# A change to a kernel

A Trainium2 kernel in Tile. Each change is traced through the code before it is run; then its result is given, and at the end why.

## The inputs

From the reference program:

~~~python
D_MODEL = 1024
BATCH = 1
SEQ = 256
DEPTH = 1
D_MIX = D_MODEL
N_MIXERS = 4
GROUP_W = D_MIX // N_MIXERS
HEAD_DIM = 64
N_HEADS_GROUP = GROUP_W // HEAD_DIM
QK_SCALE = HEAD_DIM ** -0.5
POOL_WINDOWS = (2, 4, 8, 16)
POOL_CH = GROUP_W // len(POOL_WINDOWS)
MAX_WINDOW = 16
RWKV_DECAY_LORA = 64
RWKV_A_LORA = 64
RWKV_GATE_LORA = 128
RWKV_COLS = 3 * GROUP_W + RWKV_DECAY_LORA + RWKV_A_LORA + RWKV_GATE_LORA
RWKV_GN_EPS = 64e-5
GLA_GATE_LORA = 16
GLA_GATE_TAU = 16.0
GLA_COLS = 4 * GROUP_W + GLA_GATE_LORA
CHUNK = 64
D_IN = GROUP_W + 4 * GROUP_W + RWKV_COLS + GLA_COLS
D_FF = 2816
NORM_EPS = 1e-6
GATE_FLOOR = 1e-30
DEPTH_2 = 2
GRID_W = 64
NA_HEADS = 16
NA_HEAD_DIM = D_MODEL // NA_HEADS
NA_WIN_H = 8
NA_WIN_W = 16
MLA_HEADS = 16
MLA_Q_LORA = D_MODEL // 4
MLA_KV_LORA = D_MODEL // 8
MLA_NOPE = 64
MLA_ROPE = 32
MLA_V = 64
ROPE_THETA = 10000.0
Q_BLOCK = 128
FFN_DIM = 2816
N_EXPERTS = 8
TOP_K = 2
EXPERT_DIM = 1792
_drawn_inputs = setup_inputs
def setup_inputs(seed=0):
    out = dict(first_inputs(seed))
    for name, value in second_inputs(seed + 1).items():
        if name != "x":
            out[name + "_2"] = value
    return out
def setup_inputs(seed=0):
    import zlib
    import numpy as np
    out = dict(_drawn_inputs(seed))
    spreads = {}
    factors = {'pool_b': 6.183,
     'rwkv_k_k': 3.78,
     'rwkv_ln_b': 8.0,
     'na_rpb_2': 4.934,
     'mla_q_norm_2': 8.0,
     'mla_kv_norm_2': 8.0,
     'final_norm_2': 5.563}
    for name, (base, spread) in spreads.items():
        noise = np.random.default_rng([zlib.crc32(name.encode()), seed]).standard_normal(out[name].shape)
        drawn = base * np.exp(spread * noise) if base else spread * noise
        out[name] = __import__('jax').numpy.asarray(drawn.astype(out[name].dtype))
    for name, factor in factors.items():
        out[name] = (out[name] * factor).astype(out[name].dtype)
    return out
~~~

## The kernel

This version passes the check below. Parts that the changes do not touch are left out, as marked.

~~~python
import math
from contextlib import ExitStack
import concourse.bass as bass
import concourse.tile as tile
from concourse import mybir
from concourse._compat import with_exitstack
F32 = mybir.dt.float32
F16 = mybir.dt.float16
I32 = mybir.dt.int32
AF = mybir.ActivationFunctionType
OP = mybir.AluOpType
AX = mybir.AxisListType
PSUM = bass.MemoryType.PSUM
P = 128
D = 1024
T = 256
NC8 = D // P
FF = 2816
WS = 256.0
AS = 32.0
DES = 1.0 / (WS * AS)
# ... lines 22 to 41 left out
class Kern:
    def __init__(self, ctx, tc, A, out, stop=None, start=None):
        self.start = start
        self.ctx, self.tc, self.nc, self.A, self.out, self.stop = ctx, tc, tc.nc, A, out, stop
        nc = self.nc
        pool = lambda name, bufs, **kw: ctx.enter_context(tc.tile_pool(name=name, bufs=bufs, **kw))
        self.cst = pool("cst", 1)
        self.stg = pool("stg", 6)
        self.whl = pool("whl", 3)
        self.act = pool("act", 1)
        self.wk = pool("wk", 2)
        self.pa = pool("pa", 4, space=PSUM)
        self.pm = pool("pm", 1, space=PSUM)
        self.npm = 0
        self.full = 0.0
        self.clock, self.events, self.tight, self.last = 0.0, [], False, None
        self.held, self.nhold = None, 0
# ... lines 59 to 64 stand in the diff
        self.par = self.cst.tile([P, NPAR], F32, name="par")
        self.idf = self.cst.tile([P, P], F32, name="idf")
        nc.sync.dma_start(self.xT[:, :, 0:P], A["xT"][:, :, 0:P])
        nc.sync.dma_start(self.idf, A["ident"])
        nc.sync.dma_start(self.par, A["params"])
        nc.sync.dma_start(self.xT[:, :, P:T], A["xT"][:, :, P:T])
        self.ones = self.cst.tile([P, 1], F32, name="ones")
        nc.vector.memset(self.ones, 1.0)
        self.mhalf = self.cst.tile([P, 1], F32, name="mhalf")
        nc.vector.memset(self.mhalf, -0.5)
    def col(self, name, j=0, n=1):
        c = PCOL[name] + j
        return self.par[:, c:c + n]
    BUFS = {"r2": 18, "r4": 3, "e4": 3, "h4": 4, "m4": 8, "q2": 6, "SI": 1}
    def slot(self, tag, shape, name, dt=F32):
        return self.act.tile(shape, dt, tag=tag, name=self.uid(name), bufs=self.BUFS[tag])
    def r2(self, shape, name, dt=F32):
        return self.slot("r2", shape, name, dt)
    def r4(self, shape, name, dt=F32):
        return self.slot("r4", shape, name, dt)
    def e4(self, shape, name, dt=F32):
        return self.slot("e4", shape, name, dt)
# ... lines 87 to 90 left out
    def q2t(self, shape, name, dt=F32):
        return self.slot("q2", shape, name, dt)
    def section(self):
        self.sec.close()
        self.loc = self.sec.enter_context(self.tc.tile_pool(name=self.uid("loc"), bufs=1))
    def ps(self, shape, name, dt=F32, tag=None):
        if tag is None:
            tag = ("mm", "m1", "mm", "m2")[self.npm % 4]
            self.npm += 1
        return self.pm.tile(shape, dt, tag=tag, name=self.uid(name), bufs=2 if tag == "mm" else 1)
    def uid(self, s):
        self.n += 1
        return f"{s}{self.n}"
    def stage(self):
# ... lines 105 to 107 left out
        return self.stg.tile([P, 1024], F32, tag="stg", name=self.uid("stg"))
    def wcols(self, ap, cols=2048, k=NC8, place=None, parts=None, step=512):
        nc = self.nc
        stages = []
        for c in range(0, cols, 1024):
            s = self.stage()
            nc.sync.dma_start(s[:, :min(1024, cols - c)], ap[:, c:min(cols, c + 1024)])
            stages.append(s)
        if place is None:
            hi, lo = [[self.whl.tile([P, 2048], F16, tag=n, name=self.uid("w" + n))] for n in ("hi", "lo")]
        elif place in ("r2", "q2"):
            hi, lo = [[self.slot(place, [P, 1024], "w" + n, F16) for _ in range(2)] for n in ("hi", "lo")]
        else:
            hi, lo = [[self.slot(g, [P, 2048], "w" + n, F16)] for g, n in zip(place.split() * 2, ("hi", "lo"))]
        def convert(c):
            e = min(cols, c + step)
            i, o = divmod(c, 2048 // len(hi))
            h, l = hi[i][:, o:o + e - c], lo[i][:, o:o + e - c]
            s = stages[c // 1024][:, c % 1024:c % 1024 + e - c]
            self.after(nc.scalar.activation(h, s, AF.Copy, scale=WS), 0)
            self.after(nc.vector.scalar_tensor_tensor(l, s, WS, h, op0=OP.mult, op1=OP.subtract), 1)
        w = [Chunks([t[:, :cols // len(a)].rearrange("p (k f) -> p k f", k=k // len(a)) for t in a]) for a in (hi, lo)]
        if parts is not None:
            parts.extend(lambda c=c: convert(c) for c in range(0, cols, step))
            return w
        for c in range(0, cols, step):
            convert(c)
        self.nhold -= 1
        return w
    def mm3(self, out, w, x, first, last, skip=False):
        mm = self.mm
        mm(out, w[0], x[0], start=first, stop=False, skip_group_check=skip)
        mm(out, w[1], x[0], start=False, stop=False, skip_group_check=skip)
        mm(out, w[0], x[1], start=False, stop=last, skip_group_check=skip)
        self.tick()
    def mm3n(self, out, x, w, first, last):
        self.mm(out, x[0], w[0], start=first, stop=False)
        self.mm(out, x[0], w[1], start=False, stop=False)
        self.mm(out, x[1], w[0], start=False, stop=last)
        self.tick()
    def mm(self, out, a, b, **kw):
        self.pe(self.nc.tensor.matmul(out, a, b, **kw), a, b, 1 if a.dtype == F16 else 4 if out.shape[0] > 64 else 2.5)
    def tr(self, out, a, ident):
        self.pe(self.nc.tensor.transpose(out, a, ident), a, a, 1 if a.dtype == F16 else 4)
    def pe(self, i, a, b, passes):
# ... lines 153 to 155 left out
        if self.tight and self.last is not None:
            self.order(i.ins, self.last)
        self.last = i.ins
    def weave(self, chains, fill):
        self.tight, self.last = True, None
        past = []
        at = {c: self.clock for c in chains}
# ... lines 163 to 169 left out
        while at:
            c = next((c for c in chains if c in at and at[c] <= self.clock), None)
            past.append((self.clock, self.full))
# ... lines 173 to 195 left out
    def order(self, i, before):
        self.tc.add_manual_dep(i, before.name, mybir.DependencyInfo(mybir.DependencyClass.NoSync, mybir.DependencyReason.DATA),
                               reason="order")
# ... lines 199 to 215 left out
    def small(self, n, name):
        return self.wk.tile([P, n], F32, tag="sm%d" % n, name=self.uid(name), bufs=10)
# ... lines 218 to 222 left out
        V, k = self.nc.vector, self.RK
# ... lines 224 to 234 left out
    def squares(self, x, nch, t, weights=None):
        nc = self.nc
        st = min(2, nch)
        tot = wtd = None
        for c in range(0, nch, st):
            sq = self.wk.tile([P, st, P], F32, tag="tA", name=self.uid("sq"), bufs=4)
            nc.scalar.activation(sq, x[:, c:c + st, t * P:(t + 1) * P], AF.Square)
            for i in range(st if weights is not None else 0):
                w = weights[:, c + i:c + i + 1]
                if wtd is None:
                    wtd = self.wk.tile([P, P], F32, tag="tB", name=self.uid("wtd"), bufs=3)
# ... lines 246 to 252 left out
        if st == 2:
            nc.vector.tensor_tensor(tot[:, 0, :], tot[:, 0, :], tot[:, 1, :], op=OP.add)
        return tot[:, 0, :], wtd
    def bcast(self, col, bank=None):
        pb = self.bank(bank)
        self.tr(pb[:, 0:P], col.to_broadcast([P, P]), self.idf)
        return pb[:, 0:P]
    def bank(self, acc):
        return self.pa.tile([P, 512], F32, tag="acc", name=self.uid("psn")) if acc else self.ps([P, 512], "psn", tag="m2")
    def rstd(self, x, nch, dim, t, then, acc=False):
        tot, _ = self.squares(x, nch, t)
# ... lines 264 to 272 left out
    def split(self, hi, lo, x, pb, gcols, scols, t, nch=NC8):
        nc = self.nc
        ts = slice(t * P, (t + 1) * P)
        ys = self.r4([P, NC8, P], "ny")
        V = nc.vector
        for c in range(0, nch, 2):
            if scols is not None:
                V.tensor_tensor(ys[:, c:c + 2, :], x[:, c:c + 2, ts], pb.unsqueeze(1).to_broadcast([P, 2, P]), op=OP.mult)
            for c in range(c, min(c + 2, nch)):
                y, h, g = ys[:, c, :], hi[:, c, ts], gcols[:, c:c + 1]
                if scols is None:
                    v = V.scalar_tensor_tensor(y, pb, g, x[:, c, ts], op0=OP.mult, op1=OP.mult)
                    a = nc.scalar.activation(h, y, AF.Copy)
                else:
                    s = scols[:, c:c + 1]
                    if c % 8 < 2:
                        a = nc.scalar.activation(h, y, AF.Identity, scale=g, bias=s)
                        a = nc.scalar.activation(y, y, AF.Identity, scale=g, bias=s)
                    else:
                        v = V.tensor_scalar(y, y, g, s, op0=OP.mult, op1=OP.add)
                        a = nc.scalar.activation(h, y, AF.Copy)
# ... lines 294 to 297 left out
    def norm_split(self, x, gcols, scols=None):
        h = []
        def half(t):
# ... lines 301 to 303 left out
        return h, half
    def norm_split2(self, x, g0, g1, scols):
        V, G = self.nc.vector, self.nc.gpsimd
        h = []
        g01, g0q = [self.small(8, n) for n in ("g01", "g0q")]
        def half(t):
# ... lines 310 to 315 left out
            def mean():
# ... lines 317 to 323 left out
                r2 = self.rsqrt(v2)
                r1 = self.rsqrt(v1)
                self.later(self.LAT[1] + 0.4, lambda: spread(r1, r2))
            def spread(r1, r2):
                self.split(h[0], h[1], x, self.bcast(r2), g01, scols, t)
# ... lines 329 to 332 left out
        return h, half
    def scaled_cols(self, name, n, f):
        t = self.cst.tile([P, n], F32, name=self.uid("sc"))
        self.nc.vector.tensor_scalar(t, self.col(name, 0, n), f, None, op0=OP.mult)
        return t
    def update(self, x, acc, gate, t, tail):
        ts = slice(t * P, (t + 1) * P)
        if isinstance(gate, float):
            for o in range(0, NC8, 2):
                self.nc.vector.scalar_tensor_tensor(x[:, o:o + 2, ts], acc[o // 2][:, :, ts], gate * DES, x[:, o:o + 2, ts],
                                                    op0=OP.mult, op1=OP.add)
        else:
            for o in range(NC8):
                self.nc.vector.scalar_tensor_tensor(x[:, o, ts], acc[o // 2][:, o % 2, ts], gate[:, o:o + 1], x[:, o, ts],
                                                    op0=OP.mult, op1=OP.add)
        if tail:
            self.flush()
            tail(t)
# ... lines 351 to 355 left out
                self.mm(out, *f(k, 1, 0), start=False, stop=False, skip_group_check=True)
                self.tick()
        for k in range(nk):
            for out, f, start in groups:
                self.mm(out, *f(k, 0, 1), start=False, stop=k == nk - 1, skip_group_check=True)
            self.tick()
    def proj_pairs(self, h, ws):
        ps = [self.ps([P, 2, T], "pj", tag="mm") for _ in ws]
        for t in range(2):
            self.ready(t)
            ts = slice(t * P, (t + 1) * P)
# ... lines 367 to 373 stand in the diff
        al = [self.r2([P, 4, T], "al", F16) for _ in range((nf + 3) // 4)]
        acc = [self.pa.tile([P, 2, T], F32, tag="acc", name=self.uid("acc")) for _ in range(4)]
        wd = {}
        nu = [len(pre)]
        def unit(ap, k=NC8):
            nu[0] += 1
            return self.wcols(ap, k=k, place="m4" if nu[0] <= 2 or nu[0] > nf // 2 * 3 - 4 or nu[0] % 2 == 0 else None)
        def down(d, ts):
            if d not in wd:
                wd[d] = unit(w_out[d], 2)
            w = wd[d]
            for o in range(NC8):
                for k in range(2):
                    kk = 2 * d + k
                    self.mm3(acc[o // 2][:, o % 2, ts], [a[:, k, o * P:(o + 1) * P] for a in w],
                             (ah[kk // 4][:, kk % 4, ts], al[kk // 4][:, kk % 4, ts]),
                             kk == 0 and o % 2 == 0, kk == nf - 1, skip=True)
        first = self.proj_pairs(h, [unit(w_in[f]) if f >= len(pre) else pre[f] for f in range(2)])
        for f in range(nf):
            ps = first[f] if f < 2 else self.proj_pair(h, unit(w_in[f]))
            sl = self.wk.tile([P, T], F32, tag="tA", name=self.uid("sl"), bufs=4)
            self.silu = nc.scalar.activation(sl, ps[:, 0, :], AF.Silu, scale=DES)
            a = self.wk.tile([P, T], F32, tag="tB", name=self.uid("aa"), bufs=3)
            nc.vector.scalar_tensor_tensor(a, ps[:, 1, :], DES * AS, sl, op0=OP.mult, op1=OP.mult)
# ... lines 398 to 403 stand in the diff
                for u in ada[(f - 9) * len(ada) // (nf - 9):(f - 8) * len(ada) // (nf - 9)]:
                    self.ada_unit(u)
            if f % 2 == 1 and f >= 5 and (f - 5) // 2 < nf // 2 - 3:
                down((f - 5) // 2, slice(0, T))
        for t in range(2):
            for d in range(nf // 2 - 3, nf // 2):
                down(d, slice(t * P, (t + 1) * P))
            self.update(x, acc, gate, t, tail)
        return x
    def consts_mixer(self):
        nc, A = self.nc, self.A
# ... lines 415 to 423 left out
        self.wl = self.loc.tile([P, 256], F32, name="wl")
# ... lines 425 to 428 left out
        self.pw = self.loc.tile([P, 2, P], F32, name="pw")
# ... lines 430 to 433 left out
    def _ld(self, name, shape, ap, dt, eng):
        t = self.loc.tile(shape, dt, name=name)
        eng.dma_start(t, ap)
        return t
    def cols(self, n, name):
        return self.loc.tile([P, n], F32, name=self.uid(name))
    def small_rstd(self, ps, n, scale, eps):
        v = self.small(n, "v")
        self.nc.vector.tensor_scalar(v, ps, scale, eps, op0=OP.mult, op1=OP.add)
        return self.rsqrt1(v, n)
    def mixer(self, x, h, w_in, w_out, tail=None):
        nc, A, act, wk = self.nc, self.A, self.act, self.wk
        mm = self.mm
        V, S, G = nc.vector, nc.scalar, nc.gpsimd
        TT, STT = V.tensor_tensor, V.scalar_tensor_tensor
        pmt = self.ps
        pmm = lambda shape, n: self.ps(shape, n, tag="mm")
        pat = lambda shape, n: self.pa.tile(shape, F32, tag="acc", name=self.uid(n))
        r2, m4 = self.r2, self.m4
        e4 = self.e4
        q2 = self.q2t
        tt = lambda shape, n, bufs=2: wk.tile(shape, F32, tag=n, name=self.uid(n), bufs=bufs)
# ... lines 456 to 459 left out
        def proj_pair(u):
            w = self.wcols(w_in[u])
            ps = pmt([P, 2, T], "pj")
            for j in range(2):
                projT(w, j * P, P, ps[:, j, :])
            return ps
        def projN(u):
            w = self.wcols(w_in[u])
# ... lines 468 to 475 left out
        def yout(j, y):
            S.activation(yh[:, j:j + 2, :], y, AF.Copy)
            G.tensor_tensor(yl[:, j:j + 2, :], y, yh[:, j:j + 2, :], op=OP.subtract)
        KAP = math.exp(-0.5)
        rw = [None] * 4
        first = dict(zip((3, 1), self.proj_pairs(h, [self.wcols(w_in[5 + q]) for q in (3, 1)])))
        for q in (3, 1, 0, 2):
            ps = first[q] if q in first else proj_pair(5 + q)
            pr = q2([P, 2, T], "pr")
            S.activation(pr, ps, AF.Copy, scale=DES)
            d = r2([P, 2, T], "d2")
            TT(d[:, :, 1:], pr[:, :, :T - 1], pr[:, :, 1:], op=OP.subtract)
            V.tensor_scalar(d[:, :, 0:1], pr[:, :, 0:1], -1.0, None, op0=OP.mult)
            for j in range(2):
                STT(d[:, j, :], d[:, j, :], self.col("rwkv_mu", 2 * q + j), pr[:, j, :], op0=OP.mult, op1=OP.add)
# ... lines 491 to 494 left out
        sg, av, gr = r2([P, 2, T], "sg"), r2([P, 2, T], "av"), r2([P, 2, T], "gr")
# ... lines 496 to 500 left out
        for j in range(2):
            S.activation(sg[:, j, :], psw[:, j, :], AF.Sigmoid, bias=self.col("rwkv_w0", j))
            S.activation(av[:, j, :], psa[:, j, :], AF.Sigmoid, bias=self.col("rwkv_a0", j))
        S.activation(gr, psg, AF.Copy)
        fl = lambda a: a.rearrange("p j t -> p (j t)")
        cw = r2([P, 2, T], "cw")
        V.tensor_tensor_scan(fl(cw), self.cmask, fl(sg), 0.0, op0=OP.mult, op1=OP.add)
        cm, ce = r2([P, 2, T], "cm"), r2([P, 2, T], "ce")
        TT(cm, cw, sg, op=OP.subtract)
        ch = lambda a: a.rearrange("p j (c t) -> p (j c) t", t=64)
        TT(ch(ce), ch(cw)[:, :, 63:64].to_broadcast([P, 8, 64]), ch(cw), op=OP.subtract)
        Dp = r2([P, 2, T], "Dp")
        Di, Dm, De = cw, cm, ce
        S.activation(Dp, cw, AF.Exp, scale=-KAP)
        S.activation(Di, cw, AF.Exp, scale=KAP)
        S.activation(Dm, cm, AF.Exp, scale=-KAP)
        S.activation(De, ce, AF.Exp, scale=-KAP)
        kr = r2([P, 2, T], "kr")
        ks = r2([P, 2, T], "ks")
# ... lines 520 to 556 left out
        G.tensor_tensor(Kp, kv, De, op=OP.mult)
        G.tensor_tensor(Qp, ka, De, op=OP.mult)
# ... lines 559 to 568 left out
        V.tensor_reduce(mv, pv, axis=AX.X, op=OP.add)
        V.tensor_scalar(mv, mv, 1.0 / 64, None, op0=OP.mult)
        TT(Vn, pv, mv.unsqueeze(2).to_broadcast([P, 8, 64]), op=OP.subtract)
# ... lines 572 to 605 left out
        def inverse():
            for l in range(1, 6):
# ... lines 608 to 611 left out
                for cp in range(2):
# ... lines 613 to 617 left out
                    xs.append(wk.tile([P, 4, 64], F32, tag="tB", name=self.uid("xs"), bufs=3))
# ... lines 619 to 631 left out
        ps = proj_pair(0)
# ... lines 633 to 640 left out
        G.tensor_tensor(sh(s2, 0), sh(pp, 0), sh(pp, 1), op=OP.add)
        G.tensor_tensor(sh(s4_, 0), sh(s2, 0), sh(s2, 2), op=OP.add)
# ... lines 643 to 651 left out
        G.tensor_tensor(wn, wn, sh(pp, 0), op=OP.subtract)
# ... lines 653 to 655 left out
        ps = pmt([P, T], "pga")
# ... lines 657 to 661 left out
        ps = pmt([P, 2, T], "pz")
# ... lines 663 to 668 left out
        S.activation(ab, ab, AF.Exp, scale=-1.0)
        S.activation(ab, ab, AF.Ln, bias=self.ones)
        TT(mn, mn, ab, op=OP.subtract)
        V.tensor_scalar(g4[:, 2:4, :], mn, 1.0 / 16, None, op0=OP.mult)
        ps = proj_pair(2)
# ... lines 674 to 682 left out
        S.activation(fg, ps, AF.Sigmoid, scale=DES)
# ... lines 684 to 688 left out
        ps = proj_pair(1)
        S.activation(q4[:, 0:2, :], ps, AF.Silu, scale=DES)
        V.tensor_scalar(q4[:, 0:2, :], q4[:, 0:2, :], 0.125, None, op0=OP.mult)
        ps = proj_pair(9)
        S.activation(q4[:, 2:4, :], ps, AF.Copy, scale=DES * 0.125)
        ps = proj_pair(10)
# ... lines 695 to 707 left out
        def sequence():
# ... lines 709 to 711 left out
            for c in range(4):
# ... lines 713 to 735 left out
                for j, b in heads:
                    r = slice(b, b + 64)
                    po = psO[r, j, t0:t0 + 64]
# ... lines 739 to 772 left out
        def scores():
# ... lines 774 to 782 left out
            for l in range(7):
# ... lines 784 to 808 left out
                if l in (1, 2):
                    h2 = l - 1
# ... lines 811 to 854 left out
        for h2 in range(2):
            G.memset(SC[h2][64:128, :, 0:64], 0.0)
        def outputs():
            o4 = m4([P, 4, T], "o4")
            for hp2 in range(2):
                po = pmt([P, 2, T], "po4", tag="mm")
# ... lines 861 to 902 left out
        def fill():
# ... lines 904 to 909 left out
            for i, u in enumerate((3, 11, 12, 4)):
# ... lines 911 to 924 left out
                if i < 2:
                    S.activation(vN[:, i], ps, AF.Copy, scale=DES)
                else:
                    S.activation(sgt[:, 2 * (3 - i):2 * (3 - i) + 2, :], ps, AF.Silu if i == 2 else AF.Sigmoid, scale=DES)
                if i == 1:
                    done.append("vN")
# ... lines 931 to 934 left out
            done.append("gates")
            wo = [w] + [unit(w_out[u], k=2) for u in (2, 3, 1)]
# ... lines 937 to 939 left out
            result.append(lin)
# ... lines 941 to 951 left out
        for _ in left or ():
# ... lines 953 to 959 left out
        return self.linear_rest(x, result[0], 1.0, tail, 2)
    def linear_parts(self, y, wu, order):
        acc = [self.pa.tile([P, 2, T], F32, tag="acc", name=self.uid("acc")) for _ in range(4)]
        def part(n, o, ts):
            u = order[n]
# ... lines 965 to 969 left out
    def linear_rest(self, x, lin, gate, tail, n0):
# ... lines 971 to 974 left out
        for t in range(2):
# ... lines 976 to 978 left out
            self.update(x, acc, gate, t, tail)
        return x
    def linear_res(self, x, y, w, gate, tail=None):
        wu = w if isinstance(w, list) else [self.wcols(w[u], k=2) for u in range(4)]
        return self.linear_rest(x, self.linear_parts(y, wu, range(4)), gate, tail, 0)
    def ada_begin(self):
        nc = self.nc
        self.cb = self.slot("SI", [P, D], "cb")
        nc.sync.dma_start(self.cb, self.A["c_2"].to_broadcast([P, D]))
        i = nc.scalar.activation(self.cb, self.cb, AF.Silu)
        if self.silu is not None:
            self.order(i.ins, self.silu.ins)
    def ada_unit(self, u):
        nc = self.nc
        for c in range(2):
            sv = self.stage()
            nc.sync.dma_start(sv, self.A["w_ada"][u][:, c * D:(c + 1) * D])
            nc.vector.scalar_tensor_tensor(sv, sv, 1.0, self.cb, op0=OP.mult, op1=OP.mult,
                                           accum_out=self.mod[:, 2 * u + c:2 * u + c + 1])
    def ada_end(self, l):
# ... lines 999 to 1001 left out
        for q in (0, 24):
            nc.vector.tensor_scalar(m[:, q:q + 8], m[:, q:q + 8], AS, None, op0=OP.mult)
            nc.vector.tensor_scalar(m[:, q + 8:q + 16], m[:, q + 8:q + 16], 1.0, AS, op0=OP.add, op1=OP.mult)
            nc.vector.tensor_scalar(m[:, q + 16:q + 24], m[:, q + 16:q + 24], DES, None, op0=OP.mult)
        return [m[:, 8 * q:8 * q + 8] for q in range(6)]
    def norm_out(self, x, g, out):
        nc = self.nc
        def scale(t, pb):
            ts = slice(t * P, (t + 1) * P)
            y = self.e4([P, NC8, P], "yo")
# ... lines 1012 to 1014 left out
        for t in range(2):
            self.rstd(x, NC8, D, t, lambda pb, t=t: scale(t, pb))
        self.flush()
    def proj_pair(self, h, w, nk=NC8, tag=None):
        ps = self.ps([P, 2, T], "pj", tag=tag)
        for j in range(2):
            for k in range(nk):
                self.mm3(ps[:, j, :], [a[:, k, j * P:(j + 1) * P] for a in w], (h[0][:, k, :], h[1][:, k, :]), k == 0, k == nk - 1)
        return ps
    def softmax_pv(self, ps, pr, scale, mx, v, out):
        nc = self.nc
        sm = self.wk.tile([P, 2], F32, tag="sm", name=self.uid("sm"), bufs=3)
        for t in range(2):
            nc.scalar.activation(pr[:, t, :], ps[:, t, :], AF.Exp, bias=mx[:, t:t + 1], scale=scale, accum_out=sm[:, t:t + 1])
        nc.vector.reciprocal(sm, sm)
        for t in range(2):
            nc.vector.tensor_scalar(pr[:, t, :], pr[:, t, :], sm[:, t:t + 1], None, op0=OP.mult)
        pt = self.ps([P, 2, T], "ppt", tag="m1")
        for k in range(2):
            for t in range(2):
                self.tr(pt[:, k, t * P:(t + 1) * P], pr[:, t, k * P:(k + 1) * P], self.idf)
        st = self.r4([P, 2, T], "pt")
        nc.scalar.activation(st, pt, AF.Copy)
        for k in range(2):
            self.mm(out, v(k), st[:, k, :], start=(k == 0), stop=(k == 1))
    def out_split(self, po, hi, lo):
        self.nc.scalar.activation(hi, po, AF.Copy, scale=AS)
# ... lines 1042 to 1052 stand in the diff
            ps = [self.ps([P, 2, T], "pv", tag="mm") for u in us]
            for t in range(2):
                self.ready(t)
# ... lines 1056 to 1107 stand in the diff
        cs2 = self.q2t([P, 2, T], "cs2")
        cos, sin = cs2[:, 0], cs2[:, 1]
        nc.sync.dma_start(cos, A["c_cos"])
        nc.sync.dma_start(sin, A["c_sin"])
        yh, yl = self.h4([P, NC8, T], "yh"), self.h4([P, NC8, T], "yl")
        cq, ckv = self.q2t([P, 2, T], "cq"), self.q2t([P, 1, T], "ckv")
        cqh = [self.r2([P, 2, T], n, F16) for n in ("cqh", "cql")]
        ckh = [self.r2([P, 1, T], n, F16) for n in ("ckh", "ckl")]
        gq, gkv = self.scaled_cols("mla_q_norm_2", 2, AS), self.scaled_cols("mla_kv_norm_2", 1, AS)
        wq, wkv, wkr = self.wcols(A["mla_dq"]), self.wcols(A["mla_dkv"], 1024), self.wcols(A["mla_dkr"])
        pq, pc, pk = [self.ps([P, n, T], "pd", tag=g) for n, g in ((2, "mm"), (1, "m1"), (2, "mm"))]
        groups = [(pc, wkv, 1), (pq, wq, 2), (pk, wkr, 2)]
        kr = self.q2t([P, 2, T], "kr")
        wukv = self.wcols(A["mla_ukv"], 2048, 1, "e4")
        wuqs = self.wcols(A["mla_uqs"], 1024, 2, "e4 SI")
        vn = [self.m4([P, D], "vn") for _ in range(2)]
        kh = [self.r2([P, 2, T], "kh") for _ in range(8)]
        qs = [self.r2([P, 2, T], "qs") for _ in range(2)]
        def latent_kv(t, ts):
            S.activation(ckv[:, :, ts], pc[:, :, ts], AF.Copy, scale=DES)
            self.rstd(ckv, 1, 128, t, lambda pb: self.split(ckh[0], ckh[1], ckv, pb, gkv, None, t, 1), True)
        def latent_q(t, ts):
            S.activation(cq[:, :, ts], pq[:, :, ts], AF.Copy, scale=DES)
            self.rstd(cq, 2, 256, t, lambda pb: self.split(cqh[0], cqh[1], cq, pb, gq, None, t, 2), True)
        def rope_k(t, ts):
            for j, f in enumerate((cos, sin)):
                V.scalar_tensor_tensor(kr[:, j, ts], pk[:, j, ts], DES, f[:, ts], op0=OP.mult, op1=OP.mult)
            V.tensor_tensor(kr[:, 0, ts], kr[:, 0, ts], kr[:, 1, ts], op=OP.add)
        for t in range(2):
# ... lines 1137 to 1139 left out
            for i, then in enumerate((latent_kv, latent_q, rope_k) if t else ()):
# ... lines 1141 to 1156 left out
        for i in range(8):
            nc.sync.dma_start(kh[i][64:96], kr[64:96, 0:1, :].to_broadcast([32, 2, T]))
        def values(t):
            sl = slice(t * P, (t + 1) * P)
            for g in range(2):
# ... lines 1162 to 1164 left out
                S.activation(vn[t][:, 512 * g:512 * g + 512], ps, AF.Copy, scale=DES)
        def keys(t):
            sl = slice(t * P, (t + 1) * P)
            for i in range(4):
# ... lines 1169 to 1172 left out
                for j in range(2):
                    S.activation(kh[2 * i + j][0:64, :, sl], ps[0:64, 2 * j:2 * j + 2, :], AF.Copy, scale=DES)
        def swapped(t):
# ... lines 1176 to 1180 left out
            for i in range(2):
                V.scalar_tensor_tensor(qs[i][:, :, sl], ps[:, 2 * i:2 * i + 2, :], DES, sin[:, sl].unsqueeze(1).to_broadcast([P, 2, P]),
# ... lines 1183 to 1191 left out
        wq = [self.wcols(A["mla_uq"][u], 1536, 2) for u in range(2)]
        def query(hp):
# ... lines 1194 to 1198 left out
            qh = self.r2([P, 2, T], "qh")
            tmp = self.r4([P, 2, T], "qt")
# ... lines 1201 to 1204 left out
            S.activation(qh[0:64], ps[0:64], AF.Copy, scale=DES)
            V.scalar_tensor_tensor(qh[64:96], ps[64:96], DES, cos[64:96].unsqueeze(1).to_broadcast([32, 2, T]), op0=OP.mult, op1=OP.mult)
# ... lines 1207 to 1209 left out
        pre = []
        for hp in range(8):
            if hp == 4:
                wo = [self.wcols(A["mla_w_o"][u], k=2, place="m4" if u == 3 else None) for u in range(4)]
            if hp == 5:
                pre = [self.wcols(nxt[i], place=g) for i, g in enumerate(self.PLACES[:4])]
            if hp in (6, 7):
                pre.append(self.wcols(nxt[hp - 2], place=self.PLACES[hp - 2]))
            if hp < 6:
                qhs.append(query(hp + 2))
            po = self.ps([P, T], "po", tag="m2")
            for j in range(2):
                hd = 2 * hp + j
                ps = self.ps([P, 2, T], "sc", tag="mm")
                for t in range(2):
                    self.mm(ps[:, t, :], qhs[hp][0:96, j, t * P:(t + 1) * P], kh[hp][0:96, j, :], start=True, stop=True)
                pr = self.q2t([P, 2, T], "pr")
                mx = self.wk.tile([P, 2], F32, tag="mx", name=self.uid("mx"), bufs=3)
                V.tensor_reduce(mx, ps, axis=AX.X, op=OP.max, negate=True)
                sc = 96 ** -0.5
                V.tensor_scalar(mx, mx, sc, None, op0=OP.mult)
                self.softmax_pv(ps, pr, sc, mx, lambda kt: vn[kt][:, hd * 64:hd * 64 + 64], po[64 * j:64 * j + 64, :])
            self.out_split(po, yh[:, hp], yl[:, hp])
        pre.append(self.wcols(nxt[6], place=self.PLACES[6]))
        self.linear_res(x, (yh, yl), wo, gate, tail=tail)
        return pre
    PLACES = ("m4", "m4", "e4", "e4 SI", "r2", "r2", "q2", None, None, None)
    def moe(self, x, h, gate, pre, finish):
        nc, A = self.nc, self.A
        S, V, G, mm = nc.scalar, nc.vector, nc.gpsimd, self.mm
        NE, CAP = 8, self.cap
# ... lines 1241 to 1251 left out
        def natural(t):
            for i in range(2):
                pt = self.ps([P, D], "ptn", F16, tag="mm")
# ... lines 1255 to 1259 left out
        ps = self.ps([P, 2, 8], "lg", tag="m1")
# ... lines 1261 to 1276 left out
        pr = f16v(1)
# ... lines 1278 to 1285 left out
        V.tensor_tensor(cmp_, cmp_, cmq, op=OP.add)
        V.tensor_reduce(f16v(2), cmp_, axis=AX.X, op=OP.add)
        V.tensor_scalar(f16v(3), f16v(2), 1.5, None, op0=OP.is_lt)
        msk = f16v(3)
        V.tensor_tensor(f16v(4), msk, pr, op=OP.mult)
# ... lines 1291 to 1318 left out
        def expert(e, c0, acc, first, last):
# ... lines 1320 to 1324 left out
            pt = self.ps([P, T], "pst", F16)[0:CAP]
            for t in range(2):
                self.tr(pt[:, t * P:(t + 1) * P], sel[:, t, :], idh)
            selT = self.loc.tile([P, T], F16, tag="selT", name=self.uid("selT"), bufs=2)[0:CAP]
            V.tensor_copy(selT, pt)
# ... lines 1330 to 1332 left out
            cc = self.loc.tile([P, 4], F32, tag="cc", name=self.uid("cc"), bufs=2)[0:CAP]
            V.tensor_copy(cc[:, 0:2], pc)
            V.tensor_tensor(cc[:, 2:3], cc[:, 0:1], cc[:, 1:2], op=OP.add)
            V.tensor_scalar(cc[:, 3:4], cc[:, 2:3], DES * AS / 1024.0, None, op0=OP.mult)
            xg = []
            for i in range(2):
                t_ = self.r2([P, NC8, CAP], "xg", F16)
                for q in range(2):
# ... lines 1341 to 1344 left out
                    if q == 0:
                        S.activation(t_[:, 0:4, :], pg, AF.Copy)
                    else:
                        V.tensor_copy(t_[:, 4:8, :], pg)
                xg.append(t_)
            ah, al = self.m4([P, NF, CAP], "ah", F16), self.m4([P, NF, CAP], "al", F16)
            for f2 in range(NF // 2):
# ... lines 1352 to 1359 left out
                sl = self.wk.tile([P, 2 * CAP], F32, tag="tA", name=self.uid("sl"), bufs=4)
                S.activation(sl, fl(pg[:, 0]), AF.Silu, scale=DES)
                a = self.wk.tile([P, 2 * CAP], F32, tag="tB", name=self.uid("aa"), bufs=3)
                V.scalar_tensor_tensor(a, fl(pg[:, 1]), DES * AS, sl, op0=OP.mult, op1=OP.mult)
                af, bf = fl(ah[:, 2 * f2:2 * f2 + 2, :]), fl(al[:, 2 * f2:2 * f2 + 2, :])
                S.activation(af, a, AF.Copy)
                G.tensor_tensor(bf, a, af, op=OP.subtract)
            py = [self.ps([P, 512], "py")[0:CAP] for _ in range(2)]
# ... lines 1368 to 1376 left out
            yw = [self.r2([P, D], "yw", F16)[0:CAP] for _ in range(2)]
            for g in range(2):
                cs = slice(512 * g, 512 * g + 512)
                S.activation(yw[0][:, cs], py[g], AF.Copy, scale=cc[:, 3:4])
# ... lines 1381 to 1386 left out
        V.tensor_scalar(gs, gate, 1.0 / (DES * AS), None, op0=OP.mult)
        def run(c0):
            acc = [self.pa.tile([P, 2, T], F32, tag="acc", name=self.uid("acc")) for _ in range(4)]
# ... lines 1390 to 1402 left out
    def main(self):
        A = self.A
        x = self.xT
        on = [self.start is None]
# ... lines 1407 to 1415 left out
        def begin(h, half):
            if not h:
                half(0)
                self.flush()
                half(1)
            return h
        gx = lambda name: self.scaled_cols(name, 8, AS)
        if not skip():
            h = begin(*self.norm_split(x, gx("norm_ffn1")))
            hm, half = self.norm_split(x, gx("norm_mix"))
            self.ffn(x, h, A["ffn1_w_in"], A["ffn1_w_out"], 0.5, ada=range(0, 16), tail=half if self.stop != "x1" else None)
        if at("x1"):
            return
        if not skip():
            if self.start == "x1":
                hm, half = self.norm_split(x, gx("norm_mix"))
            self.consts_mixer()
            h2, half2 = self.norm_split(x, gx("norm_ffn2"))
            if self.mixer(x, begin(hm, half), A["w_in"], A["w_out"], tail=half2 if self.stop != "x2" else None) is None:
# ... lines 1435 to 1438 left out
        if not skip():
            first = not hasattr(self, "cb")
            if first:
                self.ada_begin()
                h2, half2 = self.norm_split(x, gx("norm_ffn2"))
                for u in range(16):
                    self.ada_unit(u)
            begin(h2, half2)
            done = []
            def half3(t):
                if not done:
# ... lines 1450 to 1456 stand in the diff
        if at("xa0"):
            return
        if not hasattr(self, "cb"):
            pre = ()
            self.ada_begin()
            for u in range(32):
                self.ada_unit(u)
            sha, sca, ga, shf, scf, gf = self.ada_end(0)
            hf, half = self.norm_split(x, scf, shf)
        if not skip():
            tl = []
            def half4(t):
                if not tl:
                    tl.append(self.ada_end(1))
                    tl.extend(self.norm_split(x, tl[0][1], tl[0][0]))
                tl[2](t)
            self.ffn(x, begin(hf, half), A["ffn_gu"], A["ffn_down"], gf, ada=range(32, 48), pre=pre,
                     tail=half4 if self.stop != "xf0" else None)
# ... lines 1475 to 1481 left out
        (_, _, ga, shf, scf, gf1), hl, halfl = tl
        he, halfe = self.norm_split(x, scf, shf)
        if not skip():
            pre = self.mla(x, begin(hl, halfl), ga, tail=halfe if self.stop != "xa1" else None, nxt=A["moe_gu"])
        if at("xa1"):
            return
        if self.start == "xa1":
            pre = ()
        g = self.col("final_norm_2", 0, 8)
        if not skip():
            self.moe(x, begin(he, halfe), gf1, pre, lambda: self.dump(x) if self.stop == "xf1" else self.norm_out(x, g, self.out))
@with_exitstack
def block_kernel(ctx, tc, A, out, stop=None, start=None):
    k = Kern(ctx, tc, A, out, stop, start)
    k.main()
    k.sec.close()
def units_k(w, cols):
    import numpy as np
    return np.ascontiguousarray(w.reshape(-1, 2, P, cols).transpose(0, 2, 1, 3)).reshape(-1, P, 2 * cols)
def units_f(w, n):
    import numpy as np
    k = w.shape[0] // P
    return np.ascontiguousarray(w.reshape(k, P, -1, n).transpose(2, 1, 0, 3)).reshape(-1, P, k * n)
def units_gu(w):
    import numpy as np
    k = w.shape[0] // P
    return np.ascontiguousarray(w.reshape(k, P, 2, -1, P).transpose(3, 1, 0, 2, 4)).reshape(-1, P, k * 2 * P)
def layout(inputs):
    import numpy as np
    a = {k: np.asarray(v) for k, v in inputs.items()}
    r = {k: np.ascontiguousarray(a[k]) for k in ("rwkv_w2", "rwkv_a2", "rwkv_g2", "gla_w2", "pool_w")}
    r["params"] = np.ascontiguousarray(np.concatenate([a[n].reshape(-1, P).T for n, _ in PARAMS], axis=1))
    r["xT"] = np.ascontiguousarray(a["x"][0].T.reshape(NC8, P, T).transpose(1, 0, 2))
    for n in ("ffn1", "ffn2"):
        r[n + "_w_in"] = units_gu(a[n + "_w_in"][0])
        r[n + "_w_out"] = units_k(a[n + "_w_out"][0], D)
    w = a["w_in"][0]
    r["w_in"] = units_f(w[:, :3328], 256)
    r["w_in_ga"] = units_f(w[:, 3328:], 16)[0]
    r["w_out"] = units_k(a["w_out"][0], D)
# ... lines 1522 to 1528 stand in the diff
    w = a["mla_w_down_2"][0]
    sw = np.arange(32) ^ 1
    r["mla_dq"] = units_f(w[:, 0:256], 256)[0]
    r["mla_dkv"] = units_f(w[:, 256:384], P)[0]
    r["mla_dkr"] = units_f(np.concatenate([w[:, 384:]] * 4 + [w[:, 384:][:, sw]] * 4, axis=1), 256)[0]
    w = a["mla_w_uq_2"][0]
    r["mla_uq"] = units_f(w, 768)
    r["mla_uqs"] = units_f(w.reshape(256, 16, 96)[:, :, 64:][:, :, sw].reshape(256, 512), 512)[0]
    w = a["mla_w_ukv_2"][0].reshape(P, 16, 2, 64)
    r["mla_ukv"] = np.ascontiguousarray(w.transpose(0, 2, 1, 3)).reshape(P, 2048)
# ... lines 1539 to 1544 left out
def constants():
# ... lines 1546 to 1551 left out
    s, t = np.meshgrid(np.arange(64), np.arange(64), indexing="ij")
    lv = []
    for l in range(6):
        b = 1 << l
        lv.append(((s // (2 * b) == t // (2 * b)) & (s % (2 * b) < b) & (t % (2 * b) >= b)))
    lv = np.stack(lv, 1)
    two = lambda a: np.ascontiguousarray(np.concatenate([a, a], 0))
    r["c_lvlT"] = two(lv.astype(f))
    r["c_lvlN0"] = two(lv[:, 0].T.astype(f))
    r["c_tri"] = two(np.stack([(s < t), (s <= t)], 1).astype(f))
    r["c_id64"] = two(np.eye(64, dtype=f))
    h = np.arange(P) // 64
    r["c_blk2"] = (h[:, None] == np.arange(2)[None]).astype(f)
    r["c_blko"] = (h[:, None] == h[None]).astype(f)
    pos = np.arange(T) + 1
    c = np.empty((P, 2, T), f)
    for j in range(2):
# ... lines 1569 to 1577 stand in the diff
    co, si = np.cos(ang).astype(f), np.sin(ang).astype(f)
    r["c_cos"] = np.ascontiguousarray(np.tile(np.repeat(co, 2, 1).T, (4, 1)))
    r["c_sin"] = np.ascontiguousarray(np.tile(np.stack([-si, si], -1).reshape(T, 32).T, (4, 1)))
    i8 = np.arange(8)
    r["c_ltm"] = np.ascontiguousarray(np.broadcast_to((i8[None] < i8[:, None]).astype(f).reshape(1, 64), (P, 64)))
    i = np.arange(P)
    r["c_tri16"] = np.stack([i[:, None] < i[None], np.ones((P, P), bool)], 1).astype(np.float16)
    r["c_iota"] = np.ascontiguousarray(np.broadcast_to(i.astype(f), (P, P)))
    return r
def kernel(**inputs):
    import numpy as np
# ... lines 1589 to 1600 left out
    return np.ascontiguousarray(y.transpose(1, 0, 2).reshape(D, T).T)[None]
~~~

## The check

Each version is built for the chip and then run in the instruction-level simulator with its race detector on. The run must end, and the outputs must be finite and agree with the reference within bounds. A version can fail by a data race, a semaphore race, a deadlock, NaN or inf, wrong values, a read of memory that it has not written, or a refusal by the build. The simulator fills memory that was never written with NaN and refuses most reads of bytes that still belong to an earlier tile. Tile gives a tile its slot at its first write; tiles of one tag take their slots in the order in which the code first writes them, while other ready work may be reordered; a deadlock over slots is found when the kernel is built.

## Change 1, to the kernel above

~~~diff
--- before.py
+++ after.py
@@ -59,6 +59,7 @@
         self.silu = self.low = None
         self.n = 0
         self.nst, self.stages = 0, None
+        self.tabs = []
         self.sec = ExitStack()
         self.loc = self.sec.enter_context(tc.tile_pool(name="loc0", bufs=1))
         self.xT = self.act.tile([P, NC8, T], F32, name="xT")
@@ -367,7 +368,7 @@
             self.stream([(ps[i][:, j, ts], lambda k, a, b, w=w, j=j: (w[a][:, k, j * P:(j + 1) * P], h[b][:, k, ts]), t + j == 0)
                          for i, w in enumerate(ws) for j in range(2)])
         return ps
-    def ffn(self, x, h, w_in, w_out, gate, ada=(), tail=None, pre=()):
+    def ffn(self, x, h, w_in, w_out, gate, ada=(), tail=None, pre=(), mid=None):
         nc = self.nc
         nf = FF // P
         ah = [self.r2([P, 4, T], "ah", F16) for _ in range((nf + 3) // 4)]
@@ -398,6 +399,8 @@
             af, bf = ah[f // 4][:, f % 4, :], al[f // 4][:, f % 4, :]
             nc.scalar.activation(af, a, AF.Copy)
             self.low = nc.gpsimd.tensor_tensor(bf, a, af, op=OP.subtract)
+            if f == 12 and mid:
+                mid()
             if f == 8 and ada:
                 self.ada_begin()
             if f > 8:
@@ -1042,11 +1045,12 @@
         self.nc.vector.scalar_tensor_tensor(lo, po, AS, hi, op0=OP.mult, op1=OP.subtract)
     def na(self, x, h, gate, tail=None, nxt=None):
         nc, A = self.nc, self.A
-        win = self.loc.tile([P, 64], F32, name="nawin")
-        nc.sync.dma_start(win, A["c_nawin"])
-        rp = A["na_rpb_2"]
+        S, V, G = nc.scalar, nc.vector, nc.gpsimd
+        if not self.tabs:
+            self.na_begin()
         yh, yl = self.h4([P, NC8, T], "yh"), self.h4([P, NC8, T], "yl")
         vn = [self.m4([P, 2, 2, 256], "vn") for _ in range(2)]
+        vb = [[self.r2([P, 2, 256], "vb") for _ in range(4)] for _ in range(2)]
         def values(up):
             us = (2 * up, 2 * up + 1)
             ws = [self.wcols(A["na_qkv"][8 + u]) for u in us]
@@ -1056,52 +1060,91 @@
                 sl = slice(t * P, (t + 1) * P)
                 self.stream([(p_[:, t, :], lambda k, a, b, w=w: (h[b][:, k, sl], w[a][:, k, :]), t == 0) for p_, w in zip(ps, ws)])
             for u in us:
-                nc.scalar.activation(vn[up][:, u % 2], ps[u % 2], AF.Copy, scale=DES)
-        def bias(pair):
-            tab = self.e4([P, 2, 6, 64], "tab")
-            for i in range(2):
-                for half in range(2):
-                    src = bass.AP(tensor=rp.tensor, offset=rp.offset + (2 * pair + i) * 465 + (4 + half) * 31 - 48,
-                                  ap=[[1, 64], [31, 6], [1, 64]])
-                    nc.sync.dma_start(tab[64 * half:64 * half + 64, i], src)
-            t2 = tab.rearrange("p i r c -> p (i r) c")
-            self.order(nc.gpsimd.tensor_tensor(t2, t2, win.unsqueeze(1).to_broadcast([P, 12, 64]), op=OP.add).ins, self.low.ins)
-            return tab
+                S.activation(vn[up][:, u % 2], ps[u % 2], AF.Copy, scale=DES)
+        def blocks(up):
+            for j in range(4):
+                for r in range(4):
+                    b = 64 * (r % 2) + self.NAK[j]
+                    nc.sync.dma_start(vb[up][j][32 * r:32 * r + 32], vn[up][b:b + 32, :, r // 2, :])
+        def mask(u):
+            tab = self.tabs[u].rearrange("p m h (r c) -> p m (h r) c", c=32)
+            for m in range(2):
+                w = self.win[:, 32 * m:32 * m + 32].unsqueeze(1).to_broadcast([P, 16, 32])
+                self.order(G.tensor_tensor(tab[:, m], tab[:, m], w, op=OP.add).ins, self.low.ins)
         def qk(u):
             q, k = self.r2([P, 2, T], "q"), self.r2([P, 2, T], "k")
-            nc.scalar.activation(q[:, :, ::-1], self.proj_pair(h, self.wcols(A["na_qkv"][u]), tag="mm"), AF.Copy, scale=DES * 0.125)
-            nc.scalar.activation(k, self.proj_pair(h, self.wcols(A["na_qkv"][4 + u]), tag="mm"), AF.Copy, scale=DES)
+            ps = self.proj_pair(h, self.wcols(A["na_qkv"][u]), tag="mm")
+            for j in range(2):
+                S.activation(q[:, j].rearrange("p (n r c) -> p r n c", n=4, r=4)[:, ::-1, ::-1, ::-1],
+                             ps[:, j].rearrange("p (r n c) -> p r n c", n=4, r=4), AF.Copy, scale=DES * 0.125)
+            S.activation(k, self.proj_pair(h, self.wcols(A["na_qkv"][4 + u]), tag="mm"), AF.Copy, scale=DES)
             return q, k
+        rows = lambda a: a.rearrange("p (r c) -> p r c", c=64)
+        def pair(u, j, po):
+            q, k = qks[u][0][:, j, :], rows(qks[u][1][:, j, :])
+            ps = self.ps([P, 2, 2, P], "sc", tag="mm")
+            for m in range(2):
+                for n in range(4):
+                    i, g = n % 2, (n // 2 + n) % 2
+                    b, n = 64 * i, 2 * m + g
+                    self.mm(ps[64 * g:64 * g + 64, m, i, :], q[b:b + 64, 64 * n:64 * n + 64],
+                            k[b:b + 64, :, self.NAK[n]:self.NAK[n] + 32], start=True, stop=True)
+            pr = self.q2t([P, 4, P], "pr")
+            V.tensor_tensor(pr, ps.rearrange("p m i k -> p (m i) k"), self.tabs[u][:, :, 2 * j:2 * j + 2], op=OP.add)
+            mx, sm = [self.wk.tile([P, 4], F32, tag=n, name=self.uid(n), bufs=3) for n in ("mx", "sm")]
+            V.tensor_reduce(mx, pr, axis=AX.X, op=OP.max, negate=True)
+            for n in range(4):
+                S.activation(pr[:, n], pr[:, n], AF.Exp, bias=mx[:, n:n + 1], accum_out=sm[:, n:n + 1])
+            V.reciprocal(sm, sm)
+            V.tensor_tensor(pr, pr, sm.unsqueeze(2).to_broadcast([P, 4, P]), op=OP.mult)
+            pt = self.ps([P, 2, 2, P], "ppt", tag="m1")
+            for n in range(4):
+                self.tr(pt[:, n // 2, n % 2, :], pr[:, n], self.idf)
+            st = self.r4([P, 2, 2, P], "pt")
+            S.activation(st, pt, AF.Copy)
+            for n in range(4):
+                for i in range(2):
+                    c = (2 * j + i) * 64
+                    self.mm(rows(po[64 * i:64 * i + 64, j])[:, :, 16 * n:16 * n + 16], vb[u // 2][n][:, u % 2, c:c + 64],
+                            st[:, n // 2, i, 64 * (n % 2):64 * (n % 2) + 64], start=True, stop=True)
         values(0)
         qks = [qk(0)]
-        tabs = [bias(0), bias(1)]
+        blocks(0)
+        for u in range(3):
+            mask(u)
         for u in range(4):
-            q, k = qks[u]
             po = self.ps([P, 2, T], "po", tag="m2")
-            for i in range(4):
-                j, b, tab = i // 2, 64 * (i % 2), tabs[2 * u + i // 2][:, i % 2]
-                ps = self.ps([P, 2, T], "sc", tag="mm")
-                for t in range(2):
-                    self.mm(ps[:, t, :], q[b:b + 64, j, t * P:(t + 1) * P], k[b:b + 64, j, :], start=True, stop=True)
-                pr = self.q2t([P, 2, T], "pr")
-                mx = self.wk.tile([P, 2], F32, tag="mx", name=self.uid("mx"), bufs=3)
-                for t in range(2):
-                    o = 2 * t
-                    nc.vector.tensor_tensor_reduce(pr[:, t, :], ps[:, t, :], tab[:, o:o + 4, :].rearrange("p r c -> p (r c)"), 1.0, -3e38,
-                                                   op0=OP.add, op1=OP.max, accum_out=mx[:, t:t + 1])
-                nc.gpsimd.tensor_scalar(mx, mx, -1.0, None, op0=OP.mult)
-                self.softmax_pv(pr, pr, 1.0, mx, lambda kt: vn[u // 2][:, u % 2, kt, i * 64:i * 64 + 64], po[b:b + 64, j, :])
-                if i % 2 == 0 and u < 3:
-                    tabs.append(bias(2 * u + 2 + i // 2))
+            for j in range(2):
+                pair(u, j, po)
             if u == 0:
+                self.na_tab(3)
                 values(1)
             if u < 3:
                 qks.append(qk(u + 1))
+            if u == 0:
+                blocks(1)
+                mask(3)
             if u == 2:
                 pre = [self.wcols(nxt[f], place="m4") for f in range(2)]
             self.out_split(po[:, :, ::-1], yh[:, 2 * u:2 * u + 2], yl[:, 2 * u:2 * u + 2])
         self.linear_res(x, (yh, yl), A["na_w_o"], gate, tail=tail)
         return pre
+    NAK = (32, 24, 8, 0)
+    def na_tab(self, u):
+        rp = self.A["na_rpb_2"]
+        tab = self.e4([P, 2, 4, P], "tab")
+        for n in range(4):
+            for r in range(4):
+                src = bass.AP(tensor=rp.tensor, offset=rp.offset + 16 + (16 * r + 4 * u) * 124 + self.NAK[n] - 16 * (3 - n),
+                              ap=[[1, 16], [31, 16], [1, 32]])
+                b = 64 * (n % 2) + 16 * r
+                self.nc.sync.dma_start(tab[b:b + 16, n // 2].rearrange("p h (r c) -> p (h r) c", c=32), src)
+        self.tabs.append(tab)
+    def na_begin(self):
+        self.win = self.loc.tile([P, 64], F32, name="nawin")
+        self.nc.sync.dma_start(self.win, self.A["c_nawin"])
+        for u in range(3):
+            self.na_tab(u)
     def mla(self, x, h, gate, tail=None, nxt=None):
         nc, A = self.nc, self.A
         S, V, G = nc.scalar, nc.vector, nc.gpsimd
@@ -1450,7 +1493,7 @@
                     done.extend(self.ada_end(0))
                     self.hn_, self.half_ = self.norm_split2(x, self.col("norm_final", 0, 8), done[1], done[0])
                 self.half_(t)
-            self.ffn(x, h2, A["ffn2_w_in"], A["ffn2_w_out"], 0.5, ada=range(16, 32), tail=half3)
+            self.ffn(x, h2, A["ffn2_w_in"], A["ffn2_w_out"], 0.5, ada=range(16, 32), tail=half3, mid=self.na_begin)
             sha, sca, ga, shf, scf, gf = done
             hf, half = self.norm_split(x, scf, shf)
             pre = self.na(x, self.hn_, ga, tail=half if self.stop != "xa0" else None, nxt=A["ffn_gu"])
@@ -1522,7 +1565,8 @@
     r["c_2"] = np.ascontiguousarray(a["c_2"])
     r["w_ada"] = np.ascontiguousarray(a["w_ada_2"].reshape(2, D, 24, 2, P).transpose(0, 2, 4, 3, 1)).reshape(48, P, 2 * D)
     r["na_qkv"] = units_f(a["na_w_qkv_2"][0], 256)
-    r["na_rpb_2"] = np.ascontiguousarray(a["na_rpb_2"][0])
+    w = np.stack([a["na_rpb_2"][0][:, 4 + i:8 + i] for i in range(4)])
+    r["na_rpb_2"] = np.pad(w.reshape(-1), 16)
     r["na_w_o"] = units_k(a["na_w_o_2"][0], D)
     r["ffn_gu"] = units_gu(a["ffn_w_gu_2"][0])
     r["ffn_down"] = units_k(a["ffn_w_down_2"][0], D)
@@ -1569,9 +1613,12 @@
         for i in range(2):
             c[64 * i:64 * i + 64, j] = (f(1) / np.minimum(pos, 2 << (2 * j + i)).astype(f))[None]
     r["c_pcnt"] = c
-    q, k = np.arange(64)[:, None], np.arange(64)[None]
-    w0 = np.clip(q - 8, 0, 48)
-    r["c_nawin"] = two(np.where((k >= w0) & (k < w0 + 16), 0, -30000).astype(f)[::-1])
+    w = np.empty((2, 4, 16, 2, 32), f)
+    for n in range(4):
+        q = np.clip(16 * (3 - n) + 15 - np.arange(16) - 8, 0, 48)[:, None]
+        k = Kern.NAK[n] + np.arange(32)[None]
+        w[n % 2, :, :, n // 2] = np.where((k >= q) & (k < q + 16), 0, -30000)[None]
+    r["c_nawin"] = w.reshape(P, 64)
     t = np.arange(T)
     inv = f(10000.0) ** (-np.arange(8, dtype=f) / f(8))
     ang = np.concatenate([(t // 64).astype(f)[:, None] * inv, (t % 64).astype(f)[:, None] * inv], -1)
~~~

### Trace

1. Hunks in order.
- `__init__`: adds `self.tabs = []`.
- `ffn`: new argument `mid`, called at `f == 12`.
- `na`: window load and bias move out; adds eight `vb` tiles (tag r2), `blocks` (SBUF to SBUF DMAs from `vn`), `mask` (GpSimd adds on `tabs`), a permuted write of `q`, and `pair` (PSUM tags mm, m1, m2; `pr` in q2, `mx` and `sm` in wk, `st` in r4).
- `na_tab`, `na_begin`: `tab` [P,2,4,128] in tag e4, `win` in `loc`.
- `main`: ffn2 gets `mid=self.na_begin`.
- `layout`: `na_rpb_2` becomes a stack of four row windows, padded by 16.
- `constants`: `c_nawin` is rebuilt as [2,4,16,2,32].

2. Score matmuls in `pair`. `ps` is [P,2,2,128] fp32, 2048 bytes per partition, one bank. In the inner loop `i, g = n % 2, (n // 2 + n) % 2`:
- n=0: i=0, g=0, operands on partitions 0-63, output partitions 0-63.
- n=1: i=1, g=1, operands on 64-127, output 64-127.
- n=2: i=0, g=1, operands on 0-63, output 64-127.
- n=3: i=1, g=0, operands on 64-127, output 0-63.

For m=1 the sequence repeats, so its first matmul (rows 0-63, output 0-63) follows n=3 of m=0 (rows 64-127, output 0-63).

Each matmul contracts over K=64, so `q[0:64]` and `q[64:128]` are different row tiles. Neighbours n=0 and n=1 write different quadrants. n=1 and n=2 write partitions 64-127 of the same bank from row tiles 64 and 0. n=0 and n=3 write partitions 0-63 from row tiles 0 and 64.

3. Does anything order those writes? The Trainium skill, "PSUM — Partial Sum Buffer", states that different row tiles may not access one bank at the same time and that software must synchronise them. It also states that two TensorE writes from different row tiles of one tiling mode into one bank and quadrant raise the collision error, and that a different address in the same bank and quadrant still collides. Disjoint columns `m, i` therefore do not help.

The Trainium skill, "TensorE: Matmul & The Clock Gate", states that matmuls in distinct row groups run concurrently, starting a few nanoseconds apart. Program order in start and end does not keep them apart.

Tile gives two TensorE instructions queue order only. `self.mm` goes through `pe`, whose printed part adds at most a `NoSync` edge under `self.tight`; lines 153 to 155 are left out. All eight matmuls read `q` and `k`, which are already complete, so no wait falls between n=1 and n=2.

The removed code took both matmuls of one `ps` from one `b`, and the next head got a new `ps` tile, so row tiles never shared a bank. That separation goes with the removed block. The conflict stands from the first call, `pair(0, 0, po)`.

4. Accumulation bits. Every score matmul has `start=True, stop=True`. A later start clears bits and not data, and nothing accumulates. All of `ps` is written: g in {0,1}, m in {0,1} and i in {0,1} give eight blocks of [64,128]. The PV matmuls are also single: K=128 in full rows, column tiles 0 and 64, with outputs `rows(po[...])[:, :, 16n:16n+16]` covering all 256 columns over n=0..3. They share one row tile and so raise no conflict. The four transposes into `pt` use all 128 rows.

5. Slots in e4 (`bufs` 3). `na_begin` writes tabs 0, 1 and 2 during ffn2. The printed `ffn`, `split` (`ys` in r4), `ada_unit` and `values` allocate no e4 tile. `na_tab(3)` is issued after `pair(0,0)` and `pair(0,1)`, the last readers of tab 0, so it receives that slot. Its DMAs come in the code ahead of the weight loads of `values(1)`, and `pair(0,·)` needs only `values(0)`, `qk(0)` and `blocks(0)`, all earlier. No cycle forms. The left-out bodies of `norm_split2` and `rstd` are not counted.

6. Slots in r2 (`bufs` 18). In `na` the peak comes after u=0: `vb[0]` 4, `vb[1]` 4, and q and k of two units 4, giving 12. `ah` and `al` of ffn2 (12) are released after the last `down`, which precedes `na`'s projections through `x`. `vb[0]` is first written in `blocks(0)`, after `qk(0)`. Each `vb` is 2·256·4 = 2048 bytes, the slot size of `q`. The count fits.

7. Query layout. The output view index (r,n,c) reversed lands at 64(3−n)+16(3−r)+(15−c). Position n'·64+r'·16+c' therefore holds the token at row 3−r' and column 16(3−n')+15−c'. In `po`, position 64r'+16n'+c' holds the same token, and the reversal `po[:, :, ::-1]` maps it to 255 minus that, which is 64(3−r')+16(3−n')+15−c'. The output order is the natural one. The activation operand has three free dims and reads PSUM on ScalarE, which is legal.

8. Key windows. For n'=0, columns 48-63 have window starts 40-48, so keys 40-63 lie in 32..63. For n'=1, starts 24-39 give keys up to 54, inside 24..55. For n'=2, starts 8-23 give keys up to 38, inside 8..39. For n'=3, starts 0-7 give keys up to 22, inside 0..31. `NAK` covers every window. `c_nawin` puts n%2 on the partition half and n//2 on the column half, matching g and m.

9. Bias table. The stack is w[i,h,kr,c] = rpb[h,4+i+kr,c], with 124 elements per (i,h). The row index for query row 3−r is kr−(3−r)+7 = 4+r+kr, which matches i=r. The column index is key−query+15 = NAK[n]+kc−16(3−n)+c', which matches the offset plus partition step 1. The (h r) step of 31 over 16 entries covers four heads.

The smallest start is at n=0, r=0, u=0: 16+32−48 = 0. The largest address is at n=3, r=3, u=3: 16+60·124+15+465+31 = 7967, and the array holds 7936+32 = 7968 elements. Both ends are in bounds. Reads that spill into a neighbouring row meet the −30000 mask. All 128 partitions of `tab` are written, since b = 64(n%2)+16r.

10. Values. `vn[up][p,u,t,:]` is token 128t+p. Key row r is at t=r//2 and partition 64(r%2)+col. `blocks` copies partitions b..b+31 (at most 96..127) into `vb[32r:32r+32]` as [t→fixed, u, 256], and `pair` reads `vb[u//2][n][:, u%2, c:c+64]`. `blocks(1)` follows `values(1)` and precedes u=2. `mask(3)` precedes u=3. `self.low` is set by `ffn`. `win` is written in `na_begin` before any `mask`. The `mx` and `sm` tags grow to [P,4], a few bytes. The VectorE add has one PSUM input.

11. Weighing. Indices, bounds, slots and first writes close in steps 4 to 10. The open fault is step 3: unsynchronised TensorE writes from row tiles 0 and 64 into the same bank and quadrants of `ps`, adjacent in program order on every schedule. It is met in the first `pair` call, before any value could go wrong. The reordering by `g` separates n=0 from n=1 but leaves n=1 beside n=2 and n=3 beside the next n=0. The forecast is a PSUM bank conflict.

Verdict before the run: it fails with a data race (chance of passing: 22 in 100).

### Result

The version failed with a data race.

~~~text
PsumBankConflict: PSUM bank conflict (core 0): PE WRITE(sc915_8512) and the earlier PE WRITE(sc915_8512) both use PSUM bank 6, partitions 64-95, and nothing orders them: the earlier instruction is PE instruction #10412 and engine PE is only synchronized with PE instructions through #10410. PSUM collision: two Tensor Engine matmuls from different row tiles (stationary operands at SBUF partitions 64 and 0, tiling mode 64x64) write the same PSUM bank quadrant (partitions 64-127 and 64-127) without ordering. The PE array runs different row tiles of one tiling mode concurrently; on trn2 this is NRT error 1004 (PSUM_COLLISION) at 4 or more fp32 columns per matmul and silently wrong sums at 1-2 columns.
Prior Instruction I-8514 :  PE Matmult out=[dt.float32@sc915_8512_set+32896:[[512, 64], [1, 128]]] in=[dt.float32@k903_8359_set+32792:[[512, 64], [64, 4], [1, 32]], dt.float32@q902_8358_set+32832:[[512, 64], [1, 64]]] start_tensor_calc=True stop_tensor_calc=True tile_size=(64, 64) tile_position=(64, 64) 
Current Instruction I-8515 :  PE Matmult out=[dt.float32@sc915_8512_set+32768:[[512, 64], [1, 128]]] in=[dt.float32@k903_8359_set+24:[[512, 64], [64, 4], [1, 32]], dt.float32@q902_8358_set+64:[[512, 64], [1, 64]]] start_tensor_calc=True stop_tensor_calc=True tile_size=(64, 64) tile_position=(0, 64) 
~~~

## Trying a fix

Step 3 found this. I-8514 is n=1 of m=0, tile_position (64, 64); I-8515 is n=2, tile_position (0, 64). Both write partitions 64-127 of sc915_8512, bank 6, with PE synchronized only through #10410. A repair needs one bank per row tile, hence per head i.

~~~diff
--- before.py
+++ after.py
@@ -1083,13 +1083,15 @@
         def pair(u, j, po):
             q, k = qks[u][0][:, j, :], rows(qks[u][1][:, j, :])
-            ps = self.ps([P, 2, 2, P], "sc", tag="mm")
+            ps = [self.ps([P, 2, P], "sc", tag="mm") for _ in range(2)]
             for m in range(2):
                 for n in range(4):
                     i, g = n % 2, (n // 2 + n) % 2
                     b, n = 64 * i, 2 * m + g
-                    self.mm(ps[64 * g:64 * g + 64, m, i, :], q[b:b + 64, 64 * n:64 * n + 64],
+                    self.mm(ps[i][64 * g:64 * g + 64, m, :], q[b:b + 64, 64 * n:64 * n + 64],
                             k[b:b + 64, :, self.NAK[n]:self.NAK[n] + 32], start=True, stop=True)
             pr = self.q2t([P, 4, P], "pr")
-            V.tensor_tensor(pr, ps.rearrange("p m i k -> p (m i) k"), self.tabs[u][:, :, 2 * j:2 * j + 2], op=OP.add)
+            pv = pr.rearrange("p (m i) k -> p m i k", i=2)
+            for i in range(2):
+                V.tensor_tensor(pv[:, :, i, :], ps[i], self.tabs[u][:, :, 2 * j + i, :], op=OP.add)
             mx, sm = [self.wk.tile([P, 4], F32, tag=n, name=self.uid(n), bufs=3) for n in ("mx", "sm")]
             V.tensor_reduce(mx, pr, axis=AX.X, op=OP.max, negate=True)
~~~

Each sc tile now receives matmuls from one row tile only, and its slot is reused only after a VectorE add has read it. The two live tiles take both mm banks, as values already does, so PSUM stays at eight banks. The adds still fill all four blocks of pr in the same order. The remaining risk is a fault in the new layout or in slot order that the conflict hid; the index arithmetic of steps 7 to 10 holds. Chance of passing: 85 in 100.

The patched version passed the check.

The run confirms that the conflict is gone and the values agree; it was not run on a chip. The patch cures the fault with no added edge. "A repair needs one bank per row tile" is too strong: the message objects to a shared bank quadrant, so separate quadrants or an order would also answer it. No other printed place needs mending.

## Why change 1 failed

The rule comes from the Trainium skill, "PSUM — Partial Sum Buffer": different row tiles of one tiling mode may not write one bank and quadrant together, even at different addresses. Before the change, both matmuls of a `ps` took their operands from one `b`, and the next head had its own tile.

A chip would be harmed: the message gives error 1004 at 4 or more fp32 columns per matmul, and these have 128.

The trace in hindsight. Step 3 decided it, using step 2's indices. Recounted: 2048 bytes for `ps`, lowest bias address 0, highest 7967 of 7968, 12 r2 slots.

Step 3 left open whether the left-out part of `pe` orders the matmuls; the message settles that nothing does. Step 5 is wrong that `pair(0,·)` needs only `values(0)`, `qk(0)` and `blocks(0)`: it also reads tab 0 after `mask(0)`. Both of these are earlier too, so its conclusion stands. Steps 5 and 6 rested on left-out bodies; the build accepted the slots of the failing version and of the patched version. The patched version keeps the layouts of steps 7 to 10, and its pass agrees with them.

To carry over. When a change packs several matmuls of K=64 or less into one PSUM bank, list the operand start partition and the output partitions of each matmul. Any two from different row tiles of one tiling mode that write the same quadrant of the bank need an order beyond queue order, even at disjoint columns.
